# A change to a kernel

A Trainium2 kernel in Tile. Each change is traced through the code before it is run; then its result is given, and at the end why.

## The inputs

From the reference program:

~~~python
D_MODEL = 1024
BATCH = 1
SEQ = 2048
DEPTH = 1
CONV_CH = D_MODEL // 2
CONV_K = 31
CONV_GROUPS = 8
POOL_CH = D_MODEL // 2
POOL_WINDOWS = (2, 4, 8, 16)
N_POOL_GROUPS = len(POOL_WINDOWS)
POOL_GROUP_CH = POOL_CH // N_POOL_GROUPS
POOL_GROUP_OUT = D_MODEL // N_POOL_GROUPS
N_BRANCH = 2
COL_A_VAL = CONV_CH
COL_A_GATE = 2 * CONV_CH
COL_POOL = 2 * CONV_CH + POOL_CH
COL_GATE_A = COL_POOL + D_MODEL
IN_COLS = COL_POOL + N_BRANCH * D_MODEL
D_FF = ((8 * D_MODEL // 3 + 127) // 128) * 128
FFN_K = 3
ALPHA = (2.0 * DEPTH) ** 0.25
BETA = (8.0 * DEPTH) ** -0.25
LN_EPS = 1e-5
N_MOD = 6
kernel_name = "hybrid_conformer_pool_deepnorm_adaln_block"
_drawn_inputs = setup_inputs
def setup_inputs(seed: int = 0) -> dict:
    key = jax.random.key(seed)
    ks = jax.random.split(key, 24)
    f32 = jnp.float32
    L = DEPTH
    def nrm(k, shape, scale):
        return jax.random.normal(k, shape, f32) * scale
    def gain(k, shape):
        return 1.0 + 0.05 * jax.random.normal(k, shape, f32)
    return {
        "x": jax.random.normal(ks[0], (BATCH, SEQ, D_MODEL), f32),
        "c": jax.random.normal(ks[1], (BATCH, D_MODEL), f32),
        "w_ada": nrm(ks[2], (L, D_MODEL, N_MOD * D_MODEL), 0.5 * D_MODEL ** -0.5),
        "b_ada": nrm(ks[3], (L, N_MOD * D_MODEL), 0.02),
        "w_in": nrm(ks[4], (L, D_MODEL, IN_COLS), D_MODEL ** -0.5),
        "w_dw_a": nrm(ks[5], (L, CONV_K, CONV_CH), CONV_K ** -0.5),
        "b_dw_a": nrm(ks[6], (L, CONV_CH), 0.02),
        "ln_a_g": gain(ks[7], (L, CONV_CH)),
        "ln_a_b": nrm(ks[8], (L, CONV_CH), 0.02),
        "w_pw_a": nrm(ks[9], (L, CONV_CH, D_MODEL), BETA * CONV_CH ** -0.5),
        "w_pool": nrm(ks[10], (L, N_POOL_GROUPS, POOL_GROUP_CH, POOL_GROUP_OUT), BETA * POOL_GROUP_CH ** -0.5),
        "pool_scale": gain(ks[11], (L, D_MODEL)),
        "w_out": nrm(ks[12], (L, D_MODEL, D_MODEL), BETA * D_MODEL ** -0.5),
        "ln1_g": gain(ks[13], (L, D_MODEL)),
        "ln1_b": nrm(ks[14], (L, D_MODEL), 0.02),
        "w_up": nrm(ks[15], (L, D_MODEL, 2 * D_FF), BETA * D_MODEL ** -0.5),
        "w_dw_f": nrm(ks[16], (L, FFN_K, 2 * D_FF), FFN_K ** -0.5),
        "b_dw_f": nrm(ks[17], (L, 2 * D_FF), 0.02),
        "w_down": nrm(ks[18], (L, D_FF, D_MODEL), BETA * D_FF ** -0.5),
        "ln2_g": gain(ks[19], (L, D_MODEL)),
        "ln2_b": nrm(ks[20], (L, D_MODEL), 0.02),
    }
def setup_inputs(seed=0):
    import zlib
    import numpy as np
    out = dict(_drawn_inputs(seed))
    spreads = {}
    factors = {'b_ada': 8.0,
     'b_dw_a': 8.0,
     'ln_a_g': 33.883,
     'ln_a_b': 64.0,
     'pool_scale': 24.919,
     'ln1_b': 2.865,
     'b_dw_f': 28.287,
     'ln2_b': 2.95}
    for name, (base, spread) in spreads.items():
        noise = np.random.default_rng([zlib.crc32(name.encode()), seed]).standard_normal(out[name].shape)
        drawn = base * np.exp(spread * noise) if base else spread * noise
        out[name] = __import__('jax').numpy.asarray(drawn.astype(out[name].dtype))
    for name, factor in factors.items():
        out[name] = (out[name] * factor).astype(out[name].dtype)
    return out
~~~

## The kernel

This version passes the check below.

~~~python
from contextlib import ExitStack
import concourse.bass as bass
import concourse.tile as tile
from concourse import mybir
from concourse.masks import make_identity
from concourse._compat import with_exitstack
F32 = mybir.dt.float32
F32R = mybir.dt.float32r
AF = mybir.ActivationFunctionType
ALU = mybir.AluOpType
P = 128
D = 1024
S = 2048
T = 512
NQ = S // T
KD = D // P
CH = 512
NJ = CH // P
CK = 31
WINDOWS = (2, 4, 8, 16)
FF = 2816
NF = FF // P
G = 2
ALPHA = 2.0 ** 0.25
EPS = 1e-5
COL_VAL, COL_GATE, COL_POOL, COL_GA, COL_GB = 0, CH, 2 * CH, 3 * CH, 3 * CH + D
@with_exitstack
def decoder_block(ctx, tc, x, c, w_ada, b_ada, w_in, w_dw_a, b_dw_a, ln_a_g, ln_a_b, w_pw_a,
                  w_pool, pool_scale, w_out, ln1_g, ln1_b, w_up, w_dw_f, b_dw_f,
                  w_down, ln2_g, ln2_b, out):
    nc = tc.nc
    x, c, out = x[0], c, out[0]
    w_ada, w_in, w_pw_a, w_out, w_up, w_down = (w[0] for w in (w_ada, w_in, w_pw_a, w_out, w_up, w_down))
    const = ctx.enter_context(tc.tile_pool(name="const", bufs=1))
    dram = ctx.enter_context(tc.tile_pool(name="dram", bufs=1, space=bass.MemoryType.DRAM))
    hp = ctx.enter_context(tc.tile_pool(name="hp", bufs=2 * KD))
    gp = ctx.enter_context(tc.tile_pool(name="gp", bufs=28))
    ws = ctx.enter_context(tc.tile_pool(name="ws", bufs=4))
    xp = ctx.enter_context(tc.tile_pool(name="xp", bufs=5))
    sm = ctx.enter_context(tc.tile_pool(name="sm", bufs=6))
    ps_mm = ctx.enter_context(tc.tile_pool(name="ps_mm", bufs=6, space=bass.MemoryType.PSUM))
    ps_tr = ctx.enter_context(tc.tile_pool(name="ps_tr", bufs=2, space=bass.MemoryType.PSUM))
    def psum():
        return ps_mm.tile([P, T], F32, name="mm", tag="mm")
    def psum_tr():
        return ps_tr.tile([P, T], F32, name="tr", tag="tr")
    def hslot():
        return hp.tile([P, T], F32R, name="h", tag="h")
    def slot(dt=F32):
        return gp.tile([P, T], dt, name="g", tag="g")
    def xtile():
        return xp.tile([P, D], F32, name="xt", tag="xt")
    def rawtile():
        return ws.tile([P, D], F32, name="raw", tag="raw", bufs=3)
    def k_view(t, n):
        return t.rearrange("p (k m) -> p k m", k=n)
    ident = const.tile([P, P], F32, name="ident")
    make_identity(nc, ident)
    ones = const.tile([P, P], F32, name="ones")
    nc.vector.memset(ones, 1.0)
    mhalf = const.tile([P, 4], F32, name="mhalf")
    nc.vector.memset(mhalf, -0.5)
    rcnt = const.tile([P, 16], F32, name="rcnt")
    for t in range(15):
        nc.gpsimd.memset(rcnt[:, t:t + 1], 1.0 / (t + 1))
    par = const.tile([P, 120], F32, name="par")
    wa = const.tile([P, NJ, 32], F32, name="wa")
    wf = const.tile([P, 3, 2 * NF], F32, name="wf")
    silu_c = const.tile([P, KD], F32, name="silu_c")
    mod = const.tile([P, 4, KD], F32, name="mod")
    SH1, SC1, SH2, SC2 = range(4)
    MOD_COL = {SH1: 0, SC1: D, SH2: 3 * D, SC2: 4 * D}
    G1_COL, G2_COL = 2 * D, 5 * D
    rows = xtile()[:56, :P]
    nc.sync.dma_start(rows[48:56], c.rearrange("b (t p) -> (b t) p", p=P))
    nc.sync.dma_start(rows[0:48], b_ada.rearrange("b (t p) -> (b t) p", p=P))
    tr = psum_tr()
    nc.tensor.transpose(tr[:, :56], rows, ident[:56, :56])
    nc.vector.tensor_copy(par[:, :56], tr[:, :56])
    b_adaT, cT = par[:, 0:48], par[:, 48:56]
    lnagT, lnabT, bdwaT, pscT, bdwfT = par[:, 56:60], par[:, 60:64], par[:, 64:68], par[:, 68:76], par[:, 76:120]
    nc.scalar.activation(silu_c, cT, AF.Sigmoid)
    nc.vector.tensor_mul(silu_c, silu_c, cT)
    def load_params():
        rows = xtile()[:64, :P]
        nc.sync.dma_start(rows[0:4], ln_a_g.rearrange("b (t p) -> (b t) p", p=P))
        nc.sync.dma_start(rows[4:8], ln_a_b.rearrange("b (t p) -> (b t) p", p=P))
        nc.sync.dma_start(rows[8:12], b_dw_a.rearrange("b (t p) -> (b t) p", p=P))
        nc.sync.dma_start(rows[12:20], pool_scale.rearrange("b (t p) -> (b t) p", p=P))
        nc.sync.dma_start(rows[20:64], b_dw_f.rearrange("b (t p) -> (b t) p", p=P))
        tr = psum_tr()
        nc.tensor.transpose(tr[:, :64], rows, ident[:64, :64])
        nc.vector.tensor_copy(par[:, 56:], tr[:, :64])
        rows_a = xtile()[:CK, :CH]
        nc.sync.dma_start(rows_a, w_dw_a[0])
        tr = psum_tr()
        for j in range(NJ):
            nc.tensor.transpose(tr[:, j * 32:j * 32 + CK], rows_a[:, j * P:(j + 1) * P], ident[:CK, :CK])
        nc.vector.tensor_copy(wa[:, :, :CK], k_view(tr[:, :NJ * 32], NJ)[:, :, :CK])
        rows_f = k_view(xtile()[:2 * NF, :3 * P], 3)
        nc.sync.dma_start(rows_f, w_dw_f[0].rearrange("k (t p) -> t k p", p=P))
        tr = psum_tr()
        for k in range(3):
            nc.tensor.transpose(tr[:, k * 2 * NF:(k + 1) * 2 * NF], rows_f[:, k, :], ident[:2 * NF, :2 * NF])
        nc.vector.tensor_copy(wf, k_view(tr[:, :6 * NF], 3))
    x1_dram = [dram.tile([P, D], F32, name=f"x1_{i}") for i in range(S // P)]
    h2_dram = [[dram.tile([P, D], F32, name=f"h2_{q}_{k}") for k in range(KD // 2)] for q in range(NQ)]
    g1_dram = dram.tile([1, D], F32, name="g1_row")
    g2_dram = dram.tile([1, D], F32, name="g2_row")
    def modulation_tiles(nbs, ks):
        w = len(ks) * P
        n = T // w
        raws, accs = [], []
        for nb in nbs:
            col = MOD_COL[nb] + ks[0] * P
            raw = []
            for r in range(0, KD, n):
                t = k_view(slot(), n)
                nc.sync.dma_start(t, w_ada[r * P:(r + n) * P, col:col + w].rearrange("(k p) m -> p k m", p=P))
                raw += [t[:, i, :] for i in range(n)]
            raws.append(raw)
            accs.append(tp.tile([P, 2 * P], F32, name="ma", tag="ma", bufs=4)[:, :w])
        for i in range(KD):
            for raw, acc in zip(raws, accs):
                if i == 0:
                    nc.vector.tensor_scalar_mul(acc, raw[i], silu_c[:, i:i + 1])
                else:
                    nc.vector.scalar_tensor_tensor(acc, raw[i], silu_c[:, i:i + 1], acc, ALU.mult, ALU.add)
        tr = psum_tr()
        for m, (nb, acc) in enumerate(zip(nbs, accs)):
            for i, k in enumerate(ks):
                c0 = m * len(ks) + i
                nc.tensor.matmul(tr[:, c0:c0 + 1], lhsT=acc[:, i * P:(i + 1) * P], rhs=ones[:, 0:1],
                                 start=True, stop=True)
            c0, col = m * len(ks), MOD_COL[nb] // P + ks[0]
            nc.vector.scalar_tensor_tensor(mod[:, nb, ks[0]:ks[0] + len(ks)], tr[:, c0:c0 + len(ks)],
                                           1.0 if nb in (SC1, SC2) else 0.0, b_adaT[:, col:col + len(ks)],
                                           ALU.add, ALU.add)
    class Modulation:
        def __init__(self, col):
            self.col, self.k = col, 0
        def step(self):
            if self.k == 0:
                self.acc = xtile()
                nc.gpsimd.memset(self.acc, 0.0)
                nc.sync.dma_start(self.acc[0:1, :], b_ada[:, self.col:self.col + D])
            k = self.k
            raw = rawtile()
            nc.sync.dma_start(raw, w_ada[k * P:(k + 1) * P, self.col:self.col + D])
            with tc.high_priority():
                nc.vector.scalar_tensor_tensor(self.acc, raw, silu_c[:, k:k + 1], self.acc, ALU.mult, ALU.add)
            self.k += 1
        def to_column(self, nb):
            tr = psum_tr()
            for i in range(KD):
                nc.tensor.matmul(tr[:, i:i + 1], lhsT=self.acc[:, i * P:(i + 1) * P], rhs=ones[:, 0:1],
                                 start=True, stop=True)
            nc.vector.tensor_scalar_add(mod[:, nb, :], tr[:, :KD], 1.0 if nb in (SC1, SC2) else 0.0)
        def to_row(self, dst):
            t = xtile()
            for h in range(2):
                tr = psum_tr()
                nc.tensor.matmul(tr[0:1, :], lhsT=ones[:, 0:1], rhs=self.acc[:, h * T:(h + 1) * T],
                                 start=True, stop=True)
                nc.vector.tensor_copy(t[0:1, h * T:(h + 1) * T], tr[0:1, :])
            nc.sync.dma_start(dst, t[0:1, :])
    def split(hi, lo, src, hi_eng=None, lo_eng=None):
        if hi_eng is nc.vector:
            nc.vector.tensor_copy(hi, src)
        else:
            nc.scalar.copy(hi, src)
        (lo_eng or nc.vector).tensor_sub(lo, src, hi)
    stash = {}
    def weights(src, nk, lo_eng=None, scale=None, name=None):
        hi = ws.tile([P, D], F32R, name="whi", tag="whi")
        lo = ws.tile([P, D], F32R, name="wlo", tag="wlo")
        if name in stash:
            for t, kept in zip((hi, lo), stash[name]):
                nc.sync.dma_start(t.bitcast(F32), kept)
        else:
            raw = rawtile()
            nc.sync.dma_start(k_view(raw, nk), src)
            if scale is not None:
                nc.vector.tensor_mul(raw, raw, scale)
            split(hi, lo, raw, lo_eng=lo_eng)
            if name is not None:
                stash[name] = [dram.tile([P, D], F32, name=f"{part}_{name}") for part in ("hi", "lo")]
                for t, kept in zip((hi, lo), stash[name]):
                    nc.sync.dma_start(kept, t.bitcast(F32))
        hi, lo = k_view(hi, nk), k_view(lo, nk)
        return [hi[:, k, :] for k in range(nk)], [lo[:, k, :] for k in range(nk)]
    def in_weights(col):
        return weights(cols(w_in, col), KD, name=f"in{col}")
    def cols(w, col, n=P):
        return w[:, col:col + n].rearrange("(k p) m -> p k m", p=P)
    def product(ps, w, xs, m0=0):
        whi, wlo = w
        n = len(xs)
        ms = slice(m0, m0 + P)
        for k, (xhi, xlo) in enumerate(xs):
            nc.tensor.matmul(ps, lhsT=whi[k][:, ms], rhs=xhi, start=(k == 0), stop=False)
            nc.tensor.matmul(ps, lhsT=whi[k][:, ms], rhs=xlo, start=False, stop=False)
            nc.tensor.matmul(ps, lhsT=wlo[k][:, ms], rhs=xhi, start=False, stop=(k == n - 1))
        return ps
    def row_stats(t):
        st = sm.tile([P, 2, 6], F32, name="st", tag="st")
        for h in range(2):
            nc.vector.bn_stats(st[:, h, :], t[:, h * T:(h + 1) * T])
        mv = sm.tile([P, 2], F32, name="mv", tag="mv")
        nc.vector.bn_aggr(mv, st)
        ve = sm.tile([P, 1], F32, name="ve", tag="ve")
        nc.vector.tensor_scalar_add(ve, mv[:, 1:2], EPS)
        rs = sm.tile([P, 2], F32, name="rs", tag="rs")
        nc.gpsimd.tensor_tensor(rs[:, 0:1], ve, mhalf[:, 0:1], ALU.pow)
        return rs, mv
    def normalise(t):
        rs, mv = row_stats(t)
        nc.vector.scalar_tensor_tensor(rs[:, 1:2], mv[:, 0:1], -1.0, rs[:, 0:1], ALU.mult, ALU.mult)
        nc.scalar.activation(t, t, AF.Identity, bias=rs[:, 1:2], scale=rs[:, 0:1])
    def normalised(src):
        ts = []
        for s in src:
            t = xtile()
            nc.sync.dma_start(t, s)
            normalise(t)
            ts.append(t)
        return ts
    def transposed(xn, k):
        tr = psum_tr()
        for i in range(T // P):
            nc.tensor.transpose(tr[:, i * P:(i + 1) * P], xn[i][:, k * P:(k + 1) * P], ident)
        return tr
    def x_rows(q):
        return [x[i * P:(i + 1) * P, :] for i in range(q * (T // P), (q + 1) * (T // P))]
    def h1_tile(xn, k):
        tr = transposed(xn, k)
        t = xp.tile([P, T], F32, name="ht", tag="ht", bufs=3)
        nc.scalar.activation(t, tr, AF.Identity, bias=mod[:, SH1, k:k + 1], scale=mod[:, SC1, k:k + 1])
        hi, lo = hslot(), hslot()
        split(hi, lo, t)
        return hi, lo
    def h2_store(q):
        xn = normalised(x1_dram[q * (T // P):(q + 1) * (T // P)])
        for kk in range(KD // 2):
            t = xtile()
            for b in range(2):
                k = 2 * kk + b
                tr = transposed(xn, k)
                nc.scalar.activation(t[:, b * T:(b + 1) * T], tr, AF.Identity,
                                     bias=mod[:, SH2, k:k + 1], scale=mod[:, SC2, k:k + 1])
                if b == 1:
                    nc.sync.dma_start(h2_dram[q][kk], t)
                yield
    def h2_pair(q, kk, alloc):
        t = rawtile()
        nc.sync.dma_start(t, h2_dram[q][kk])
        h = []
        for b in range(2):
            hi, lo = alloc(), alloc()
            split(hi, lo, t[:, b * T:(b + 1) * T], hi_eng=nc.vector if b else None, lo_eng=nc.vector)
            h.append((hi, lo))
        return h
    def h2_load(q, alloc):
        return [p for kk in range(KD // 2) for p in h2_pair(q, kk, alloc)]
    def modulation_row(col, dst):
        m = Modulation(col)
        for k in range(KD):
            m.step()
            if k == KD - 1:
                m.to_row(dst)
            yield
    def modulation_column(nb):
        m = Modulation(MOD_COL[nb])
        for k in range(KD):
            m.step()
            if k == KD - 1:
                m.to_column(nb)
            yield
    def advance(task):
        if task is not None:
            next(task, None)
    START = ((0, 1), (2, 3), (4, 5), (6, 7))
    FIRST = (0, 2, 4, 6)
    s1 = ExitStack()
    tp = s1.enter_context(tc.tile_pool(name="tp", bufs=2))
    h, first, xn = [], [], None
    for ks in START:
        modulation_tiles((SC1, SH1), ks)
        if xn is None:
            xn = normalised(x_rows(0))
        for k in ks:
            h.append(h1_tile(xn, k))
            n = len(first)
            if k in FIRST:
                first.append(in_weights((COL_VAL if n % 2 else COL_GATE) + n // 2 * P))
    load_params()
    def glu_weights(col):
        return first.pop(0) if first else in_weights(col)
    def evacuate(dst, ps, sg, scale=None):
        with tc.high_priority():
            if scale is None:
                nc.vector.tensor_mul(dst, ps, sg)
            else:
                nc.vector.scalar_tensor_tensor(dst, ps, scale, sg, ALU.mult, ALU.mult)
    KA = 1
    def merge(q, ya, sga, ms):
        task = {0: lambda: modulation_row(G1_COL, g1_dram), 1: lambda: modulation_column(SC2),
                2: lambda: modulation_row(G2_COL, g2_dram)}.get(q, lambda: None)()
        if q + 1 < NQ:
            xn = normalised(x_rows(q + 1))
        h = []
        mg = []
        for j in range(KD):
            if j % 2 == 0:
                w = weights(cols(w_pw_a, j * P, 2 * P), NJ, name=f"pw{j}")
            pa = product(psum(), w, ya, (j % 2) * P)
            nc.vector.tensor_mul(sga[j], pa, sga[j])
            nc.vector.tensor_add(ms[j], ms[j], sga[j])
            hi, lo = slot(F32R), slot(F32R)
            split(hi, lo, ms[j])
            mg.append((hi, lo))
            if q + 1 < NQ:
                h.append(h1_tile(xn, j))
            elif j % 2 == 1:
                h += h2_pair(0, j // 2, hslot)
            advance(task)
        return h, mg
    def project(q, mg):
        task = modulation_column(SH2) if q == 1 else None
        zs = []
        for i in range(T // P):
            z = xtile()
            n = q * (T // P) + i
            nc.sync.dma_start(z, x[n * P:(n + 1) * P, :])
            zs.append(z)
        for hh in range(2):
            cl = slice(hh * T, (hh + 1) * T)
            po = [psum() for _ in range(T // P)]
            g1b = None
            if q == 0:
                g1b = xtile()
                for k in range(2):
                    nc.sync.dma_start(g1b[:, k * T:(k + 1) * T], g1_dram[:, cl].broadcast_to([P, T]))
            for k in range(KD):
                if k % 2 == 0:
                    whi, wlo = weights(w_out[k * P:(k + 2) * P, cl].rearrange("(k p) m -> p k m", p=P), 2,
                                       scale=g1b, name=f"out{hh}_{k}")
                for i in range(T // P):
                    tk = slice(i * P, (i + 1) * P)
                    mhi, mlo = mg[k]
                    nc.tensor.matmul(po[i], lhsT=mhi[:, tk], rhs=whi[k % 2], start=(k == 0), stop=False)
                    nc.tensor.matmul(po[i], lhsT=mhi[:, tk], rhs=wlo[k % 2], start=False, stop=False)
                    nc.tensor.matmul(po[i], lhsT=mlo[:, tk], rhs=whi[k % 2], start=False, stop=(k == KD - 1))
                if k % 2 == 0:
                    advance(task)
            for i in range(T // P):
                nc.vector.scalar_tensor_tensor(zs[i][:, cl], zs[i][:, cl], ALPHA, po[i], ALU.mult, ALU.add)
        gb = []
        for v in (ln1_g, ln1_b):
            for hh in range(2):
                t = slot()
                nc.sync.dma_start(t, v[:, hh * T:(hh + 1) * T].broadcast_to([P, T]))
                gb.append(t)
        for i in range(T // P):
            z = zs[i]
            normalise(z)
            for hh in range(2):
                cl = slice(hh * T, (hh + 1) * T)
                nc.vector.tensor_mul(z[:, cl], z[:, cl], gb[hh])
                nc.vector.tensor_add(z[:, cl], z[:, cl], gb[2 + hh])
            nc.sync.dma_start(x1_dram[q * (T // P) + i], z)
    yh = uh = None
    for q in range(NQ):
        ys, cs = [], []
        nyh = tp.tile([P, NJ, 30], F32, name="yh", tag="yh")
        for j in range(NJ):
            pg = product(psum(), glu_weights(COL_GATE + j * P), h)
            sg = tp.tile([P, T], F32, name="sg", tag="sg", bufs=3)
            nc.scalar.activation(sg, pg, AF.Sigmoid)
            pv = product(psum(), glu_weights(COL_VAL + j * P), h)
            y = tp.tile([P, 30 + T], F32, name="y", tag="y", bufs=5)
            if q == 0:
                nc.gpsimd.memset(y[:, :30], 0.0)
            else:
                nc.gpsimd.tensor_copy(y[:, :30], yh[:, j, :])
            evacuate(y[:, 30:], pv, sg)
            nc.gpsimd.tensor_copy(nyh[:, j, :], y[:, T:])
            ys.append(y)
            o = tp.tile([P, T], F32, name="cs", tag="cs", bufs=NJ)
            nc.scalar.activation(o, y[:, :T], AF.Identity, bias=bdwaT[:, j:j + 1], scale=wa[:, j, 0:1])
            cs.append(o)
        yh = nyh
        if q > 0:
            project(q - 1, mg)
        pooled = []
        nuh = tp.tile([P, 4, 15], F32, name="uh", tag="uh")
        for g, w in enumerate(WINDOWS):
            pu = product(psum(), in_weights(COL_POOL + g * P), h)
            u = tp.tile([P, 15 + T], F32, name="u", tag="u")
            if q == 0:
                nc.gpsimd.memset(u[:, :15], 0.0)
            else:
                nc.gpsimd.tensor_copy(u[:, :15], uh[:, g, :])
            nc.scalar.copy(u[:, 15:], pu)
            nc.gpsimd.tensor_copy(nuh[:, g, :], u[:, T:])
            cur, d = u, 1
            while d < w:
                nxt = tp.tile([P, 15 + T], F32, name="us", tag="us", bufs=3)
                a = 15 - (w - 2 * d)
                nc.vector.tensor_add(nxt[:, a:], cur[:, a:], cur[:, a - d:15 + T - d])
                cur, d = nxt, 2 * d
            pd = tp.tile([P, 15 + T], F32, name="us", tag="us", bufs=3)[:, :T]
            nc.vector.scalar_tensor_tensor(pd, cur[:, 15:], 1.0 / w, u[:, 15:], ALU.mult, ALU.subtract)
            if q == 0:
                nc.vector.tensor_mul(pd[:, :w - 1], cur[:, 15:15 + w - 1], rcnt[:, :w - 1])
                nc.vector.tensor_sub(pd[:, :w - 1], pd[:, :w - 1], u[:, 15:15 + w - 1])
            hi, lo = slot(F32R), slot(F32R)
            split(hi, lo, pd)
            pooled.append((hi, lo))
        uh = nuh
        for jj in range(0, NJ, 2):
            for k in range(1, CK):
                for j in (jj, jj + 1):
                    nc.vector.scalar_tensor_tensor(cs[j], ys[j][:, k:k + T], wa[:, j, k:k + 1], cs[j],
                                                   ALU.mult, ALU.add)
        task = h2_store(q - 2) if q >= 2 else None
        whi, wlo = weights(w_pool[0].rearrange("g p m -> p g m"), 4, name="pool")
        ms = []
        for j in range(KD):
            pg = product(psum(), in_weights(COL_GB + j * P), h)
            sg = tp.tile([P, T], F32, name="sg", tag="sg", bufs=3)
            nc.scalar.activation(sg, pg, AF.Sigmoid)
            g = j // 2
            pb = product(psum(), (whi[g:g + 1], wlo[g:g + 1]), [pooled[g]], (j % 2) * P)
            m = slot()
            evacuate(m, pb, sg, pscT[:, j:j + 1])
            ms.append(m)
            advance(task)
        def ytemp():
            return tp.tile([P, 30 + T], F32, name="y", tag="y", bufs=5)[:, :T]
        ya = []
        def branch_norm():
            s, s2 = ytemp(), ytemp()
            nc.vector.tensor_add(s, cs[0], cs[1])
            nc.vector.tensor_add(s2, cs[2], cs[3])
            nc.vector.tensor_add(s, s, s2)
            yield
            pm = psum_tr()
            nc.tensor.matmul(pm, lhsT=ones, rhs=s, start=True, stop=True)
            sq = []
            for j in range(NJ):
                nc.vector.scalar_tensor_tensor(cs[j], pm, -1.0 / CH, cs[j], ALU.mult, ALU.add)
                t = ytemp()
                nc.scalar.activation(t, cs[j], AF.Square)
                sq.append(t)
            nc.vector.tensor_add(sq[0], sq[0], sq[1])
            nc.vector.tensor_add(sq[2], sq[2], sq[3])
            nc.vector.tensor_add(sq[0], sq[0], sq[2])
            yield
            yield
            pvv = psum_tr()
            for i in range(T // P):
                nc.tensor.matmul(pvv[:, i:i + 1], lhsT=sq[0][:, i * P:(i + 1) * P], rhs=ones[:, 0:1],
                                 start=True, stop=True)
            ve = sm.tile([P, 4], F32, name="ve4", tag="ve4")
            nc.vector.tensor_scalar(ve, pvv[:, :4], 1.0 / CH, EPS, ALU.mult, ALU.add)
            rs = sm.tile([P, 4], F32, name="rs4", tag="rs4")
            nc.gpsimd.tensor_tensor(rs, ve, mhalf, ALU.pow)
            yield
            pr = psum_tr()
            for i in range(T // P):
                nc.tensor.matmul(pr[:, i * P:(i + 1) * P], lhsT=rs[:, i:i + 1].broadcast_to([P, P]), rhs=ident,
                                 start=True, stop=True)
            for j in range(NJ):
                nc.vector.tensor_mul(cs[j], cs[j], pr)
                nc.scalar.activation(cs[j], cs[j], AF.Silu, bias=lnabT[:, j:j + 1], scale=lnagT[:, j:j + 1])
                hi, lo = slot(F32R), slot(F32R)
                split(hi, lo, cs[j], hi_eng=nc.vector)
                ya.append((hi, lo))
        task = branch_norm()
        sga = []
        for j in range(KD):
            pg = product(psum(), in_weights(COL_GA + j * P), h)
            t = slot()
            nc.scalar.activation(t, pg, AF.Sigmoid)
            sga.append(t)
            if j >= KA:
                advance(task)
        for _ in task:
            pass
        h, mg = merge(q, ya, sga, ms)
    project(NQ - 1, mg)
    s1.close()
    tp = ctx.enter_context(tc.tile_pool(name="tp2", bufs=4))
    ap = ctx.enter_context(tc.tile_pool(name="ap2", bufs=1))
    NT = 2 * T // P
    g2b = ap.tile([P, D], F32, name="g2b")
    nc.sync.dma_start(g2b, g2_dram.broadcast_to([P, D]))
    groups = [range(g0, g0 + 2) for g0 in range(0, 16, 2)] + [range(16, 19), range(19, 22)]
    ORD, FUSED, MULP, ADDV = range(8), (6, 7), (0, 2, 4), ()
    def finish(hf, acc):
        ln2g, ln2b = xtile(), xtile()
        nc.sync.dma_start(ln2g, ln2_g.broadcast_to([P, D]))
        nc.sync.dma_start(ln2b, ln2_b.broadcast_to([P, D]))
        for i in range(NT) if hf == 0 else ORD:
            z = acc[i]
            n = hf * NT + i
            if hf == 1 and i in FUSED:
                rs, mv = row_stats(z)
                for hh in range(2):
                    cl = slice(hh * T, (hh + 1) * T)
                    nc.vector.scalar_tensor_tensor(z[:, cl], z[:, cl], mv[:, 0:1], ln2g[:, cl], ALU.subtract, ALU.mult)
                for hh in range(2):
                    cl = slice(hh * T, (hh + 1) * T)
                    nc.vector.scalar_tensor_tensor(z[:, cl], z[:, cl], rs[:, 0:1], ln2b[:, cl], ALU.mult, ALU.add)
                    nc.sync.dma_start(out[n * P:(n + 1) * P, cl], z[:, cl])
                continue
            normalise(z)
            (nc.gpsimd if hf == 1 and i in MULP else nc.vector).tensor_mul(z, z, ln2g)
            for hh in range(2):
                cl = slice(hh * T, (hh + 1) * T)
                (nc.vector if hf == 1 and i in ADDV else nc.gpsimd).tensor_add(z[:, cl], z[:, cl], ln2b[:, cl])
            nc.sync.dma_start(out[n * P:(n + 1) * P, :], z)
    def up_weights(t):
        return weights(cols(w_up, t * P), KD, lo_eng=nc.vector if t % 2 else nc.gpsimd)
    def up(t, w, s):
        halo = sub_halo.get(t) if s else (None if hf == 0 else uh[:, t, :])
        pu = product(psum(), w, hs[s])
        o = tp.tile([P, T], F32, name="cv", tag="cv")
        nc.scalar.activation(o, pu, AF.Identity, bias=bdwfT[:, t:t + 1], scale=wf[:, 2, t:t + 1])
        nh = nuh[:, t, :] if s else sm.tile([P, 2], F32, name="sh", tag="sh")
        nc.scalar.copy(nh, pu[:, T - 2:])
        sub_halo[t] = nh
        nc.vector.scalar_tensor_tensor(o[:, 1:], pu[:, :T - 1], wf[:, 1, t:t + 1], o[:, 1:], ALU.mult, ALU.add)
        nc.vector.scalar_tensor_tensor(o[:, 2:], pu[:, :T - 2], wf[:, 0, t:t + 1], o[:, 2:], ALU.mult, ALU.add)
        if halo is not None:
            nc.vector.scalar_tensor_tensor(o[:, 0:1], halo[:, 1:2], wf[:, 1, t:t + 1], o[:, 0:1], ALU.mult, ALU.add)
            nc.vector.scalar_tensor_tensor(o[:, 0:2], halo, wf[:, 0, t:t + 1], o[:, 0:2], ALU.mult, ALU.add)
        return o
    def gated(gt, v):
        nc.scalar.activation(gt, gt, AF.Gelu_apprx_tanh)
        nc.vector.tensor_mul(v, v, gt)
        hi, lo = slot(F32R), slot(F32R)
        split(hi, lo, v, lo_eng=nc.gpsimd)
        return hi, lo
    def down_weights(j):
        return weights(w_down[j * P:(j + 1) * P, :].rearrange("p (k m) -> p k m", k=2), 2, scale=g2b,
                       lo_eng=nc.gpsimd)
    def half_streams(hf, first=None):
        return [first or h2_load(2 * hf, hslot), h2_load(2 * hf + 1, lambda: slot(F32R))]
    uh = None
    hs = half_streams(0, h)
    acc_before = None
    for hf in range(2):
        nuh = tp.tile([P, 2 * NF, 2], F32, name="fh", tag="fh", bufs=2)
        acc = [ap.tile([P, D], F32, name=f"acc{i}") for i in range(NT)]
        for gi, group in enumerate(groups):
            task = h2_store(gi + 1) if hf == 0 and gi in (1, 2) else None
            fs, wds, sub_halo = [], [], {}
            for j in group:
                wg = up_weights(NF + j)
                if j in (0, NF - 1):
                    wv = up_weights(j)
                    f = [gated(up(NF + j, wg, s), up(j, wv, s)) for s in range(2)]
                else:
                    gt = [up(NF + j, wg, s) for s in range(2)]
                    advance(task)
                    advance(task)
                    wv = up_weights(j)
                    f = [gated(gt[s], up(j, wv, s)) for s in range(2)]
                    advance(task)
                    advance(task)
                fs.append(f)
                wds.append(down_weights(j))
            last = gi == len(groups) - 1
            if last and hf == 0:
                hs = half_streams(1)
            if gi == 0 and hf == 1:
                finish(0, acc_before)
            for i in range(NT):
                s, tk = i // 4, slice((i % 4) * P, (i % 4 + 1) * P)
                if gi == 0:
                    z = xtile()
                    nc.sync.dma_start(z, x1_dram[hf * NT + i])
                for hh in range(2):
                    cl = slice(hh * T, (hh + 1) * T)
                    pd = psum()
                    for n, (f, (whi, wlo)) in enumerate(zip(fs, wds)):
                        fhi, flo = f[s]
                        end = n == len(fs) - 1
                        nc.tensor.matmul(pd, lhsT=fhi[:, tk], rhs=whi[hh], start=(n == 0), stop=False)
                        nc.tensor.matmul(pd, lhsT=fhi[:, tk], rhs=wlo[hh], start=False, stop=False)
                        nc.tensor.matmul(pd, lhsT=flo[:, tk], rhs=whi[hh], start=False, stop=end)
                    if gi == 0:
                        nc.vector.scalar_tensor_tensor(acc[i][:, cl], z[:, cl], ALPHA, pd, ALU.mult, ALU.add)
                    else:
                        nc.vector.tensor_add(acc[i][:, cl], acc[i][:, cl], pd)
        uh, acc_before = nuh, acc
    finish(1, acc_before)
_INS = ["x", "c", "w_ada", "b_ada", "w_in", "w_dw_a", "b_dw_a", "ln_a_g", "ln_a_b", "w_pw_a",
        "w_pool", "pool_scale", "w_out", "ln1_g", "ln1_b", "w_up", "w_dw_f", "b_dw_f",
        "w_down", "ln2_g", "ln2_b"]
_OUTS = [((1, S, D), "float32")]
def kernel(**inputs):
    import numpy as _np
    import concourse.bacc as _bacc
    import concourse.tile as _tile
    from concourse import mybir as _mybir
    from concourse.bass_utils import run_bass_kernel_spmd as _run
    nc = _bacc.Bacc("TRN2", target_bir_lowering=False, num_devices=1)
    arrays, args = {}, []
    for name in _INS:
        a = _np.ascontiguousarray(inputs[name])
        arrays[f"in_{name}_dram"] = a
        args.append(nc.dram_tensor(f"in_{name}_dram", a.shape, _mybir.dt.from_np(a.dtype), kind="ExternalInput").ap())
    for i, (shape, dtype) in enumerate(_OUTS):
        dt = _mybir.dt.from_np(_np.dtype(dtype))
        args.append(nc.dram_tensor(f"out_{i}_dram", shape, dt, kind="ExternalOutput").ap())
    with _tile.TileContext(nc, schedule_with_timeline_sim=True) as tc:
        decoder_block(tc, *args)
    r = _run(nc, [arrays], core_ids=[0])
    return r.results[0]["out_0_dram"]
~~~

## The check

Each version is built for the chip and then run in the instruction-level simulator with its race detector on. The run must end, and the outputs must be finite and agree with the reference within bounds. A version can fail by a data race, a semaphore race, a deadlock, NaN or inf, wrong values, a read of memory that it has not written, or a refusal by the build. The simulator fills memory that was never written with NaN and refuses most reads of bytes that still belong to an earlier tile. Tile gives a tile its slot at its first write; tiles of one tag take their slots in the order in which the code first writes them, while other ready work may be reordered; a deadlock over slots is found when the kernel is built.

## Change 1, to the kernel above

~~~diff
--- before.py
+++ after.py
@@ -1,4 +1,5 @@
 from contextlib import ExitStack
+from itertools import chain
 import concourse.bass as bass
 import concourse.tile as tile
 from concourse import mybir
@@ -244,24 +245,50 @@
         for kk in range(KD // 2):
             t = xtile()
             for b in range(2):
-                k = 2 * kk + b
+                k = kk + b * KD // 2
                 tr = transposed(xn, k)
                 nc.scalar.activation(t[:, b * T:(b + 1) * T], tr, AF.Identity,
                                      bias=mod[:, SH2, k:k + 1], scale=mod[:, SC2, k:k + 1])
                 if b == 1:
                     nc.sync.dma_start(h2_dram[q][kk], t)
                 yield
-    def h2_pair(q, kk, alloc):
-        t = rawtile()
-        nc.sync.dma_start(t, h2_dram[q][kk])
-        h = []
-        for b in range(2):
-            hi, lo = alloc(), alloc()
-            split(hi, lo, t[:, b * T:(b + 1) * T], hi_eng=nc.vector if b else None, lo_eng=nc.vector)
-            h.append((hi, lo))
-        return h
-    def h2_load(q, alloc):
-        return [p for kk in range(KD // 2) for p in h2_pair(q, kk, alloc)]
+    class Operands:
+        def __init__(self, hf, alloc):
+            self.q, self.alloc, self.n = (2 * hf, 2 * hf + 1), alloc, 0
+            self.t = {o: [] for o in ("x11", "t1", "t2", "x22", "t3", "x21", "t4")}
+        def load(self, parts):
+            r = rawtile()
+            for dst, (n, kk, k) in enumerate(parts):
+                nc.sync.dma_start(r[:, dst * T:(dst + 1) * T], h2_dram[self.q[n]][kk][:, k * T:(k + 1) * T])
+            return r[:, :T], r[:, T:]
+        def put(self, name, src):
+            hi, lo = self.alloc(), self.alloc()
+            split(hi, lo, src)
+            self.t[name].append((hi, lo))
+        def step(self):
+            kk, stage = self.n % 4, self.n // 4
+            self.n += 1
+            if stage == 0:
+                x11, x12 = self.load([(0, kk, 0), (1, kk, 0)])
+                self.put("x11", x11)
+                nc.vector.tensor_sub(x12, x12, x11)
+                self.put("t1", x12)
+            elif stage == 1:
+                x11, x12 = self.load([(0, kk, 0), (1, kk, 0)])
+                x22, t2 = self.load([(1, kk, 1)])
+                self.put("x22", x22)
+                nc.vector.tensor_sub(x12, x12, x11)
+                nc.vector.tensor_sub(t2, x22, x12)
+                self.put("t2", t2)
+            else:
+                x11, x21 = self.load([(0, kk, 0), (0, kk, 1)])
+                x12, x22 = self.load([(1, kk, 0), (1, kk, 1)])
+                self.put("x21", x21)
+                nc.vector.tensor_sub(x22, x22, x12)
+                self.put("t3", x22)
+                nc.vector.tensor_sub(x21, x21, x11)
+                nc.vector.tensor_sub(x21, x21, x22)
+                self.put("t4", x21)
     def modulation_row(col, dst):
         m = Modulation(col)
         for k in range(KD):
@@ -321,11 +348,9 @@
             mg.append((hi, lo))
             if q + 1 < NQ:
                 h.append(h1_tile(xn, j))
-            elif j % 2 == 1:
-                h += h2_pair(0, j // 2, hslot)
             advance(task)
         return h, mg
-    def project(q, mg):
+    def project(q, mg, gb=None, steps=None):
         task = modulation_column(SH2) if q == 1 else None
         zs = []
         for i in range(T // P):
@@ -353,14 +378,14 @@
                     nc.tensor.matmul(po[i], lhsT=mlo[:, tk], rhs=whi[k % 2], start=False, stop=(k == KD - 1))
                 if k % 2 == 0:
                     advance(task)
+                for _ in range((steps or {}).get((hh, k), 0)):
+                    operands.step()
             for i in range(T // P):
                 nc.vector.scalar_tensor_tensor(zs[i][:, cl], zs[i][:, cl], ALPHA, po[i], ALU.mult, ALU.add)
-        gb = []
-        for v in (ln1_g, ln1_b):
+        gb = gb or [slot() for _ in range(4)]
+        for i, v in enumerate((ln1_g, ln1_b)):
             for hh in range(2):
-                t = slot()
-                nc.sync.dma_start(t, v[:, hh * T:(hh + 1) * T].broadcast_to([P, T]))
-                gb.append(t)
+                nc.sync.dma_start(gb[2 * i + hh], v[:, hh * T:(hh + 1) * T].broadcast_to([P, T]))
         for i in range(T // P):
             z = zs[i]
             normalise(z)
@@ -489,114 +514,195 @@
         for _ in task:
             pass
         h, mg = merge(q, ya, sga, ms)
-    project(NQ - 1, mg)
     s1.close()
-    tp = ctx.enter_context(tc.tile_pool(name="tp2", bufs=4))
-    ap = ctx.enter_context(tc.tile_pool(name="ap2", bufs=1))
-    NT = 2 * T // P
-    g2b = ap.tile([P, D], F32, name="g2b")
-    nc.sync.dma_start(g2b, g2_dram.broadcast_to([P, D]))
-    groups = [range(g0, g0 + 2) for g0 in range(0, 16, 2)] + [range(16, 19), range(19, 22)]
-    ORD, FUSED, MULP, ADDV = range(8), (6, 7), (0, 2, 4), ()
-    def finish(hf, acc):
+    tp = ctx.enter_context(tc.tile_pool(name="tp2", bufs=1))
+    HALF = 2 * T // P
+    def extra():
+        return tp.tile([P, T], F32R, name="ex", tag="ex", bufs=12)
+    def otile():
+        return tp.tile([P, D], F32, name="o", tag="o", bufs=4)
+    def from_pools(*parts):
+        order = [fn for fn, n in parts for _ in range(n)]
+        return lambda: order.pop(0)()
+    def rslot():
+        return slot(F32R)
+    operands = Operands(0, from_pools((hslot, 16), (extra, 12), (rslot, 28)))
+    gb = [t[:, hh * T:(hh + 1) * T] for t in (otile(), otile()) for hh in range(2)]
+    project(NQ - 1, mg, gb, {(0, 0): 1, (0, 1): 1, (0, 2): 1, (0, 3): 1, (0, 4): 1, (0, 5): 1, (0, 6): 1, (0, 7): 1,
+                             (1, 0): 1, (1, 2): 1, (1, 5): 1, (1, 7): 1})
+    f_dram = [[dram.tile([P, D], F32, name=f"f{hf}_{j}") for j in range(NF)] for hf in range(2)]
+    class UpWeights:
+        def __init__(self, seq):
+            self.seq, self.n, self.cur, self.r = seq, 0, None, None
+        def load(self, t):
+            raw = rawtile()
+            nc.sync.dma_start(k_view(raw, KD), cols(w_up, t * P))
+            return raw[:, :T], raw[:, T:]
+        def sub(self, x, y, out=None, op=ALU.subtract):
+            out = tp.tile([P, T], F32, name="st", tag="st", bufs=2) if out is None else out
+            nc.gpsimd.tensor_tensor(out, x, y, op)
+            return out
+        def prepare(self):
+            if self.n >= 7 * len(self.seq):
+                return None
+            i, j = self.n % 7, self.seq[self.n // 7]
+            if i == 0:
+                self.r = (self.load(NF + j), self.load(j))
+            (a11, a12), (a21, a22) = self.r
+            if i == 0:
+                src = a11
+            elif i == 1:
+                src = self.s = self.sub(a21, a22, op=ALU.add)
+            elif i == 2:
+                src = self.s = self.sub(self.s, a11)
+            elif i == 3:
+                src = self.sub(a12, self.s)
+            elif i == 4:
+                src = self.sub(a11, a21, a21)
+            elif i == 5:
+                src = a12
+            else:
+                src = a22
+            b = self.n % 2
+            if b == 0:
+                self.cur = (ws.tile([P, D], F32R, name="whi", tag="whi"), ws.tile([P, D], F32R, name="wlo", tag="wlo"))
+            hi, lo = (t[:, b * T:(b + 1) * T] for t in self.cur)
+            split(hi, lo, src, lo_eng=nc.gpsimd if i > 3 else None)
+            self.n += 1
+            return k_view(hi, NJ), k_view(lo, NJ)
+    def strassen(ps, w, xs):
+        whi, wlo = w
+        for k, (xhi, xlo) in enumerate(xs):
+            nc.tensor.matmul(ps, lhsT=whi[:, k, :], rhs=xhi, start=(k == 0), stop=False)
+            nc.tensor.matmul(ps, lhsT=whi[:, k, :], rhs=xlo, start=False, stop=False)
+            nc.tensor.matmul(ps, lhsT=wlo[:, k, :], rhs=xhi, start=False, stop=(k == len(xs) - 1))
+    def conv(o, y, t, right):
+        a = T if right else 0
+        nc.scalar.activation(o[:, a:a + T], y, AF.Identity, bias=bdwfT[:, t:t + 1], scale=wf[:, 2, t:t + 1])
+        for d, tap in ((1, 1), (2, 0)):
+            n = T - d if right else T
+            dst = o[:, a + d:a + d + n]
+            nc.vector.scalar_tensor_tensor(dst, y[:, :n], wf[:, tap, t:t + 1], dst, ALU.mult, ALU.add)
+        if right:
+            nc.scalar.copy(nuh[:, t, :], y[:, T - 2:])
+        elif uh is not None:
+            nc.vector.scalar_tensor_tensor(o[:, 0:1], uh[:, t, 1:2], wf[:, 1, t:t + 1], o[:, 0:1], ALU.mult, ALU.add)
+            nc.vector.scalar_tensor_tensor(o[:, 0:2], uh[:, t, :], wf[:, 0, t:t + 1], o[:, 0:2], ALU.mult, ALU.add)
+    def down_weights(k, hh, scale):
+        cl = slice(hh * T, (hh + 1) * T)
+        return weights(w_down[k * P:(k + 2) * P, cl].rearrange("(k p) m -> p k m", p=P), 2, scale=scale,
+                       name=f"down{hh}_{k}")
+    def down(ps, i, k, fhi, flo, whi, wlo):
+        tk = slice(i * P, (i + 1) * P)
+        nc.tensor.matmul(ps, lhsT=fhi[:, tk], rhs=whi, start=(k == 0), stop=False)
+        nc.tensor.matmul(ps, lhsT=fhi[:, tk], rhs=wlo, start=False, stop=False)
+        nc.tensor.matmul(ps, lhsT=flo[:, tk], rhs=whi, start=False, stop=(k == NF - 1))
+    def finish(z, n, halves):
+        if not halves:
+            normalise(z)
+            nc.vector.tensor_mul(z, z, ln2g)
+            nc.vector.tensor_add(z, z, ln2b)
+            nc.sync.dma_start(out[n * P:(n + 1) * P, :], z)
+            return
+        rs, mv = row_stats(z)
+        for hh in range(2):
+            cl = slice(hh * T, (hh + 1) * T)
+            nc.vector.scalar_tensor_tensor(z[:, cl], z[:, cl], mv[:, 0:1], ln2g[:, cl], ALU.subtract, ALU.mult)
+        for hh in range(2):
+            cl = slice(hh * T, (hh + 1) * T)
+            nc.vector.scalar_tensor_tensor(z[:, cl], z[:, cl], rs[:, 0:1], ln2b[:, cl], ALU.mult, ALU.add)
+            nc.sync.dma_start(out[n * P:(n + 1) * P, cl], z[:, cl])
+    uh = None
+    for hf in range(2):
+        nuh = tp.tile([P, 2 * NF, 2], F32, name="fh", tag="fh", bufs=2)
+        task = chain(h2_store(2), h2_store(3)) if hf == 0 else None
+        up_w = UpWeights(range(NF))
+        ready = [up_w.prepare() for _ in range(7)]
+        fs = [[None] * NF for _ in range(2)]
+        def load_f(m, ks, alloc):
+            for k in ks:
+                fs[m][k] = alloc()
+                nc.sync.dma_start(fs[m][k], f_dram[hf][k][:, m * T:(m + 1) * T])
+        def hslot32():
+            return hp.tile([P, T], F32, name="h", tag="h")
+        for j in range(NF):
+            xs = operands.t
+            gate, value = NF + j, j
+            og, ov = otile(), otile()
+            def multiply(name, alloc=psum):
+                ps = alloc()
+                strassen(ps, ready.pop(0), xs[name])
+                ready.append(up_w.prepare())
+                if j and name in ("x11", "t2", "t3", "t4"):
+                    advance(task)
+                return ps
+            p1 = multiply("x11")
+            p5 = multiply("t1")
+            u2 = multiply("t2")
+            nc.vector.tensor_add(u2, u2, p1)
+            nc.vector.tensor_add(p5, p5, u2)
+            c12 = multiply("x22")
+            nc.vector.tensor_add(c12, c12, p5)
+            conv(og, c12, gate, True)
+            p7 = multiply("t3")
+            nc.vector.tensor_add(p5, p5, p7)
+            nc.vector.tensor_add(u2, u2, p7)
+            conv(ov, p5, value, True)
+            c11 = multiply("x21")
+            nc.vector.tensor_add(c11, c11, p1)
+            conv(og, c11, gate, False)
+            nc.scalar.activation(og, og, AF.Gelu_apprx_tanh)
+            c21 = multiply("t4", psum_tr)
+            nc.vector.tensor_add(c21, c21, u2)
+            conv(ov, c21, value, False)
+            nc.vector.tensor_mul(ov, ov, og)
+            nc.sync.dma_start(f_dram[hf][j], ov)
+        uh = nuh
+        load_f(0, range(16), hslot32)
+        load_f(0, range(16, NF), slot)
+        load_f(1, range(NF), slot)
+        if hf == 0:
+            operands = Operands(1, from_pools((hslot, 16), (rslot, 28), (extra, 12)))
+        steps = {(0, 3): 1, (0, 8): 1, (0, 13): 1, (0, 18): 1, (0, 20): 1,
+                 (1, 1): 1, (1, 5): 1, (1, 9): 1, (1, 15): 1} if hf == 0 else {}
         ln2g, ln2b = xtile(), xtile()
         nc.sync.dma_start(ln2g, ln2_g.broadcast_to([P, D]))
         nc.sync.dma_start(ln2b, ln2_b.broadcast_to([P, D]))
-        for i in range(NT) if hf == 0 else ORD:
-            z = acc[i]
-            n = hf * NT + i
-            if hf == 1 and i in FUSED:
-                rs, mv = row_stats(z)
-                for hh in range(2):
-                    cl = slice(hh * T, (hh + 1) * T)
-                    nc.vector.scalar_tensor_tensor(z[:, cl], z[:, cl], mv[:, 0:1], ln2g[:, cl], ALU.subtract, ALU.mult)
-                for hh in range(2):
-                    cl = slice(hh * T, (hh + 1) * T)
-                    nc.vector.scalar_tensor_tensor(z[:, cl], z[:, cl], rs[:, 0:1], ln2b[:, cl], ALU.mult, ALU.add)
-                    nc.sync.dma_start(out[n * P:(n + 1) * P, cl], z[:, cl])
-                continue
-            normalise(z)
-            (nc.gpsimd if hf == 1 and i in MULP else nc.vector).tensor_mul(z, z, ln2g)
+        for m in range(2):
+            zs = []
+            for i in range(T // P):
+                z = otile()
+                nc.sync.dma_start(z, x1_dram[hf * HALF + m * (T // P) + i])
+                zs.append(z)
             for hh in range(2):
                 cl = slice(hh * T, (hh + 1) * T)
-                (nc.vector if hf == 1 and i in ADDV else nc.gpsimd).tensor_add(z[:, cl], z[:, cl], ln2b[:, cl])
-            nc.sync.dma_start(out[n * P:(n + 1) * P, :], z)
-    def up_weights(t):
-        return weights(cols(w_up, t * P), KD, lo_eng=nc.vector if t % 2 else nc.gpsimd)
-    def up(t, w, s):
-        halo = sub_halo.get(t) if s else (None if hf == 0 else uh[:, t, :])
-        pu = product(psum(), w, hs[s])
-        o = tp.tile([P, T], F32, name="cv", tag="cv")
-        nc.scalar.activation(o, pu, AF.Identity, bias=bdwfT[:, t:t + 1], scale=wf[:, 2, t:t + 1])
-        nh = nuh[:, t, :] if s else sm.tile([P, 2], F32, name="sh", tag="sh")
-        nc.scalar.copy(nh, pu[:, T - 2:])
-        sub_halo[t] = nh
-        nc.vector.scalar_tensor_tensor(o[:, 1:], pu[:, :T - 1], wf[:, 1, t:t + 1], o[:, 1:], ALU.mult, ALU.add)
-        nc.vector.scalar_tensor_tensor(o[:, 2:], pu[:, :T - 2], wf[:, 0, t:t + 1], o[:, 2:], ALU.mult, ALU.add)
-        if halo is not None:
-            nc.vector.scalar_tensor_tensor(o[:, 0:1], halo[:, 1:2], wf[:, 1, t:t + 1], o[:, 0:1], ALU.mult, ALU.add)
-            nc.vector.scalar_tensor_tensor(o[:, 0:2], halo, wf[:, 0, t:t + 1], o[:, 0:2], ALU.mult, ALU.add)
-        return o
-    def gated(gt, v):
-        nc.scalar.activation(gt, gt, AF.Gelu_apprx_tanh)
-        nc.vector.tensor_mul(v, v, gt)
-        hi, lo = slot(F32R), slot(F32R)
-        split(hi, lo, v, lo_eng=nc.gpsimd)
-        return hi, lo
-    def down_weights(j):
-        return weights(w_down[j * P:(j + 1) * P, :].rearrange("p (k m) -> p k m", k=2), 2, scale=g2b,
-                       lo_eng=nc.gpsimd)
-    def half_streams(hf, first=None):
-        return [first or h2_load(2 * hf, hslot), h2_load(2 * hf + 1, lambda: slot(F32R))]
-    uh = None
-    hs = half_streams(0, h)
-    acc_before = None
-    for hf in range(2):
-        nuh = tp.tile([P, 2 * NF, 2], F32, name="fh", tag="fh", bufs=2)
-        acc = [ap.tile([P, D], F32, name=f"acc{i}") for i in range(NT)]
-        for gi, group in enumerate(groups):
-            task = h2_store(gi + 1) if hf == 0 and gi in (1, 2) else None
-            fs, wds, sub_halo = [], [], {}
-            for j in group:
-                wg = up_weights(NF + j)
-                if j in (0, NF - 1):
-                    wv = up_weights(j)
-                    f = [gated(up(NF + j, wg, s), up(j, wv, s)) for s in range(2)]
-                else:
-                    gt = [up(NF + j, wg, s) for s in range(2)]
-                    advance(task)
-                    advance(task)
-                    wv = up_weights(j)
-                    f = [gated(gt[s], up(j, wv, s)) for s in range(2)]
-                    advance(task)
-                    advance(task)
-                fs.append(f)
-                wds.append(down_weights(j))
-            last = gi == len(groups) - 1
-            if last and hf == 0:
-                hs = half_streams(1)
-            if gi == 0 and hf == 1:
-                finish(0, acc_before)
-            for i in range(NT):
-                s, tk = i // 4, slice((i % 4) * P, (i % 4 + 1) * P)
-                if gi == 0:
-                    z = xtile()
-                    nc.sync.dma_start(z, x1_dram[hf * NT + i])
-                for hh in range(2):
-                    cl = slice(hh * T, (hh + 1) * T)
-                    pd = psum()
-                    for n, (f, (whi, wlo)) in enumerate(zip(fs, wds)):
-                        fhi, flo = f[s]
-                        end = n == len(fs) - 1
-                        nc.tensor.matmul(pd, lhsT=fhi[:, tk], rhs=whi[hh], start=(n == 0), stop=False)
-                        nc.tensor.matmul(pd, lhsT=fhi[:, tk], rhs=wlo[hh], start=False, stop=False)
-                        nc.tensor.matmul(pd, lhsT=flo[:, tk], rhs=whi[hh], start=False, stop=end)
-                    if gi == 0:
-                        nc.vector.scalar_tensor_tensor(acc[i][:, cl], z[:, cl], ALPHA, pd, ALU.mult, ALU.add)
-                    else:
-                        nc.vector.tensor_add(acc[i][:, cl], acc[i][:, cl], pd)
-        uh, acc_before = nuh, acc
-    finish(1, acc_before)
+                po = [psum() for _ in range(T // P)]
+                end = hf == 1 and m == 1 and hh == 1
+                late, g2b = [], None
+                if hf == 0 and m == 0:
+                    g2b = xtile()
+                    for b in range(2):
+                        nc.sync.dma_start(g2b[:, b * T:(b + 1) * T], g2_dram[:, cl].broadcast_to([P, T]))
+                for k in range(NF):
+                    if k % 2 == 0:
+                        w = down_weights(k, hh, g2b)
+                    fhi, flo = extra(), extra()
+                    split(fhi, flo, fs[m][k])
+                    late.append((k, fhi, flo, w[0][k % 2], w[1][k % 2]))
+                    if not end or k < NF - 6:
+                        for i in range(T // P):
+                            down(po[i], i, *late[-1])
+                        late.pop()
+                    for _ in range(steps.get((hh, k), 0) if m else 0):
+                        operands.step()
+                for i in range(T // P):
+                    for l in late:
+                        down(po[i], i, *l)
+                    nc.vector.scalar_tensor_tensor(zs[i][:, cl], zs[i][:, cl], ALPHA, po[i], ALU.mult, ALU.add)
+                    if hh == 1:
+                        finish(zs[i], hf * HALF + m * (T // P) + i, end and i == 3)
+        while hf == 0 and operands.n < 12:
+            operands.step()
 _INS = ["x", "c", "w_ada", "b_ada", "w_in", "w_dw_a", "b_dw_a", "ln_a_g", "ln_a_b", "w_pw_a",
         "w_pool", "pool_scale", "w_out", "ln1_g", "ln1_b", "w_up", "w_dw_f", "b_dw_f",
         "w_down", "ln2_g", "ln2_b"]
~~~

### Trace

1. The diff, in order.
- Import `chain`.
- `h2_store`: the half written at `b*T` is now `k = kk + b*KD//2`.
- `h2_pair`/`h2_load` give way to `Operands`: raw tiles (3 slots), seven operand names.
- `merge`: the last quarter no longer loads h2.
- `project`: takes `gb` and `steps`.
- `s1.close()` now precedes `project(NQ - 1, ...)`; pool tp2 has tags ex (12), o (4), st (2), fh (2).
- `UpWeights`: whi/wlo split into halves, gpsimd sums.
- `strassen`, `conv`, the multiply loop with PSUM sums, `f_dram`.
- Down projection with reloaded f, `late`, new `finish`.

2. Is the `h2_store` index consistent with its readers? `b * KD // 2` is 0 or 4, so tile kk holds chunks kk and kk+4. `load([(0, kk, 0), (1, kk, 0)])` gives the first K half for the left and right quarters; index 1 gives the second K half. `raw[:, :T]` of the up weights is chunks 0..3. Both halves match.

3. Is the algebra right? Weights, in order: a11, S1=a21+a22, S2=S1-a11, S4=a12-S2, S3=a11-a21, a12, a22. Operands: x11, t1=x12-x11, t2=x22-t1, x22, t3=x22-x12, x21, t4=x21-x11-t3. The sums give u2=P1+P6 and c12=P3+P5+u2. Then p5 becomes P5+u2+P7=C22, u2 becomes P1+P6+P7, c11=P2+P1, and c21=a22·t4+u2. Since t4 is the negative of Winograd's T4, plus is correct. `ready` pops in the same order as the seven names are multiplied.

4. Does `sub(a11, a21, a21)` destroy a needed value? a21 is last needed in S1 at i=1; i=4 uses it as output only after reading it. The st tag has two slots: S1, S2, then a12-S2 in S1's slot. It closes.

5. Do the weight slots suffice? The first seven prepares use tiles 0..3, with n=6 in the first half of tile 3. n=7 fills its second half after product 0. n=8 needs slot 0 after product 1, and both halves of tile 0 are then read. At the end 154 is even, and the prepares past it return None and are never popped. Raw: two per j out of three; the next pair needs the free one and the one last read at i=5. No cycle.

6. Do the first operands fit? Seven names × 4 chunks × 2 = 56 = 16+12+28. Stages 0 and 1 in hh=0 take 16 h, 12 ex and 4 g tiles, with 16 g held by `mg`: 20 of 28. Stage 2 adds 6 each. After (1,0): 10 plus 14 of mg. After (1,2): 16+10. After (1,5): 22+4. After (1,7): 28+0. Each fits 28. `gb` lives in two o tiles, so it takes no g slot.

7. Second operands: `load_f` takes 16 h tiles and 6+22=28 g tiles. In m=1, stage 0 takes 16 h tiles released by m=0. (0,20) takes 4 of 6 free g slots. (1,1): 8 against 6+2. (1,5): 12 against 12. (1,9): 16 against 16. (1,15): 22 against 22. Three remaining steps take 18 = 6 g + 12 ex. The fit is exact, and no reader that frees a slot stands behind its taker.

8. SBUF space: old tp2 plus ap2 was 8192+704+4096+32768 = 45760 bytes. New tp2 is 24576+16384+4096+704 = 45760. The sh tag of sm is gone, so the total does not grow.

9. PSUM slots: p1, p5, u2, c12, p7, c11 are the six mm banks; c21 takes tr. p1 is last read by the c11 add, before the next j needs it in a cycle-free order. The down phase holds four.

10. Convolution edges: the right half is written first at columns 512..1023. The left pass with d=1 covers 1..512 and with d=2 covers 2..513, adding the left tail onto the right's first columns. `nuh` takes the right product's last two columns, and hf=1 reads them as `uh`. For hf=0 `uh is not None` is false. Gelu runs only after both passes on og.

11. Who writes what before a read? `h2_store(0)` and `(1)` finish in the q=2 and q=3 loops, eight advances each. The chain needs 16 advances and gets 4×21. x1 rows 12..15 come from the earlier `project(3)`. In stage 1 only x22's half of the second raw is loaded, and the other half is first written by `tensor_sub(t2, x22, x12)`. Stashed down weights are written with `g2b` in hf=0, m=0, and reread after. xt slots: 4+1 in `h2_store`; later ln2g, ln2b and two g2b.

12. Last phase: `late` holds k=16..21, 12 ex tiles and three weight pairs out of four. Each bank group still starts with k=0 and stops at k=21. It closes.

13. Are the new operands legal? `tensor_add(u2, u2, p1)` has both tensor inputs in PSUM, as do the p5, c12, c11 and c21 adds. The Trainium skill page on PSUM says a VectorE instruction may take at most one tensor input from PSUM; given two, the chip reads the second as zeros and reports no error. On silicon these sums would lose terms. The page names no refusal by the compiler, and nothing printed shows whether the simulator models the zero read. Output dtype is F32, which PSUM accepts. This stays the one open risk: wrong values if modelled, a build refusal if checked.

14. Weighing: slots, space, algebra, edges and first writers all close, several of them exactly. The riskiest new access is the pair of PSUM inputs in the adds of the multiply loop. No printed line closes it; an arithmetic simulator that reads both operands would give the correct sums traced in step 3. The forecast is a pass in the check, with real doubt from step 13.

Verdict before the run: it passes the check (chance of passing: 62 in 100).

### Result

The version was refused by the build.

~~~text
AssertionError: tensor_tensor: in0 and in1 cannot both be in PSUM; an instruction reads at most one non-scalar input from PSUM (copy one to SBUF first)
  line 726, in kernel: decoder_block(tc, *args)
  line 642, in decoder_block: nc.vector.tensor_add(u2, u2, p1)
~~~

## Trying a fix

Step 13 found this fault. Line 642, `nc.vector.tensor_add(u2, u2, p1)`, is the first of its adds, and the build refuses `in0` and `in1` both in PSUM. A repair must put one input of every listed add in SBUF; `p1`, `u2` and `p5` cover them all.

~~~diff
--- before.py
+++ after.py
@@ -637,9 +637,9 @@
                     advance(task)
                 return ps
-            p1 = multiply("x11")
-            p5 = multiply("t1")
-            u2 = multiply("t2")
-            nc.vector.tensor_add(u2, u2, p1)
-            nc.vector.tensor_add(p5, p5, u2)
+            p1, u2, p5 = [xp.tile([P, T], F32, name="ht", tag="ht", bufs=3) for _ in range(3)]
+            nc.scalar.copy(p1, multiply("x11"))
+            m5 = multiply("t1")
+            nc.vector.tensor_add(u2, multiply("t2"), p1)
+            nc.vector.tensor_add(p5, m5, u2)
             c12 = multiply("x22")
             nc.vector.tensor_add(c12, c12, p5)
~~~

Each of the seven adds now has one PSUM input at most. The three sums take the three `ht` slots, whose only other user, `h1_tile`, ends in `merge` of quarter 2, so SBUF does not grow. Each slot frees before the same sum of the next `j`. PSUM banks free earlier than before. The remaining doubt is a fault past line 642, in scheduling, slots or accuracy, that the refusal hid; a pass is likelier. Chance of passing: 77 in 100.

The patched version passed the check.

The run confirms that the refusal is gone and that no slot or accuracy fault hidden behind it fails the check; the patched version was not run on a chip. The patch cures the fault: every add keeps its sum and has an SBUF input. It gives up holding `p1`, `u2` and `p5` in PSUM and adds one ScalarE copy. `multiply` could instead return SBUF copies, at the price of more copies and slots.

## Why change 1 failed

A VectorE instruction may take at most one non-scalar input from PSUM. The Trainium skill's PSUM page gives that limit, and the builder enforces it for `tensor_tensor`. Before the change, the VectorE work on matmul results met it: `up` combined `pu` with `o` in SBUF, and the down projection added `pd` to `acc[i]` in SBUF.

On a chip. The build refuses this version, so no program exists and nothing reaches a chip.

The trace in hindsight. Step 13 named the rule and listed the offending adds, all but `nc.vector.tensor_add(u2, u2, p7)`, but it treated enforcement as unknown, and step 14 forecast a pass on the supposition that a simulator reads both operands. Nothing printed supported that supposition, and the check counts a refusal by the build as a failure. A plain breach of a stated rule, on every `j`, should have decided the forecast.

Step 8 holds: the old tp2 and ap2 recount as 4 × 2048 + 704 + 9 × 4096 = 45760, and the new sum is also 45760. Step 7's count of g slots is exact, and the patched version keeps those lines.

To carry over. When a change starts combining matmul results before they leave PSUM, mark the memory of the tensor inputs of every VectorE instruction: two from PSUM break the skill page's rule, and this builder refuses them in a `tensor_tensor`. Pointer scalars do not count, nor do the inputs of the page's two `MATCH_VALUE_LOAD` pairs.
